# A change to a kernel

A Trainium2 kernel in raw Bass. Each change is traced through the code before it is run; then its result is given, and at the end why.

## The inputs

From the reference program:

~~~python
D_MODEL = 1024
BATCH = 1
SEQ = 256
DEPTH = 2
A_HEADS = 4
A_HEAD_DIM = 128
D_A = A_HEADS * A_HEAD_DIM
CHUNK = 128
B_GROUPS = 4
D_B = D_MODEL - D_A
B_CONV = 3
D_IN_AB = 2 * D_A + 3 * D_B
D_RNN = D_MODEL
LRU_HEADS = 8
LRU_HEAD_DIM = D_RNN // LRU_HEADS
C_CONV = 4
LRU_C = 8.0
N_GROUPS = 4
EXPERTS_PER_GROUP = 8
N_EXPERTS = N_GROUPS * EXPERTS_PER_GROUP
TOP_K = 2
D_EXPERT = 512
MOE_BLOCK = 128
N_EVEN = (DEPTH + 1) // 2
N_ODD = DEPTH // 2
EPS = 1e-6
POOL_WINDOWS = (2, 4, 8, 16)
POOL_GROUPS = len(POOL_WINDOWS)
POOL_GROUP_DIM = D_MODEL // 8
POOL_DIM = POOL_GROUPS * POOL_GROUP_DIM
POOL_WMAX = max(POOL_WINDOWS)
HEAD_DIM = 64
N_Q_HEADS = D_MODEL // 128
N_KV_HEADS = 2
GQA_GROUP = N_Q_HEADS // N_KV_HEADS
ATTN_DIM = N_Q_HEADS * HEAD_DIM
KV_DIM = N_KV_HEADS * HEAD_DIM
WINDOW = 128
BLOCK = 128
ROPE_THETA = 500000.0
ROT_DIM = HEAD_DIM // 4
N_BRANCHES = 2
IN_DIM = POOL_DIM + ATTN_DIM + 2 * KV_DIM + N_BRANCHES * D_MODEL
D_FF = 2816
def setup_inputs(seed=0):
    out = dict(first_inputs(seed))
    for name, value in second_inputs(seed + 1).items():
        if name != "x":
            out[name + "_2"] = value
    return out
def setup_inputs(seed=0):
    import zlib
    import numpy as np
    out = dict(_drawn_inputs(seed))
    spreads = {}
    factors = {'c_b_a': 8.0,
     'c_b_x': 5.849,
     'moe_b_rg': 4.089,
     'q_norm_2': 8.0,
     'k_norm_2': 8.0,
     'sinks_2': 46.118}
    for name, (base, spread) in spreads.items():
        noise = np.random.default_rng([zlib.crc32(name.encode()), seed]).standard_normal(out[name].shape)
        drawn = base * np.exp(spread * noise) if base else spread * noise
        out[name] = __import__('jax').numpy.asarray(drawn.astype(out[name].dtype))
    for name, factor in factors.items():
        out[name] = (out[name] * factor).astype(out[name].dtype)
    return out
~~~

## The kernel

This version passes the check below. Parts that the changes do not touch are left out, as marked.

~~~python
import numpy as np
import concourse.bass as bass
from concourse import mybir
from concourse.alu_op_type import AluOpType as ALU
F32 = mybir.dt.float32
I32 = mybir.dt.int32
BF16 = mybir.dt.bfloat16
F32R = mybir.dt.float32r
ACTF = mybir.ActivationFunctionType
X = mybir.AxisListType.X
P = 128
D = 1024
KD = D // P
T = 256
TT = T // P
# ... lines 16 to 18 left out
N_GROUPS, PER_GROUP = 4, 8
N_EXP = N_GROUPS * PER_GROUP
D_EXP = 512
FE = D_EXP // P
CAP = 32
QUAD = P // CAP
QUADS = N_EXP // QUAD
D_FF = 2816
GF = 2
# ... lines 28 to 36 left out
RING = 6
CHUNK = 256
RING_F = KD * CHUNK
EXP_F = KD * D_EXP
WORK_F = 8320
SCRATCH_F = 10080
def constant_table():
    i = np.arange(P)
    parts = [("ident", np.eye(P)), ("ones", np.ones((P, P))), ("mean", np.full((P, P), 1.0 / D))]
# ... lines 46 to 48 left out
    parts.append(("iota", np.tile(np.arange(CAP, dtype=np.float64), (P, 1))))
    parts.append(("rank_g", np.tile(N_GROUPS - np.arange(N_GROUPS), (P, 1))))
    parts.append(("rank_e", np.tile(N_EXP - np.arange(N_EXP), (P, 1))))
# ... lines 52 to 57 left out
    parts.append(("rcount", np.tile(cnt.reshape(1, -1), (P, 1))))
# ... lines 59 to 61 left out
    where, at = {}, 0
    for name, v in parts:
        where[name] = (at, v.shape[1])
        at += v.shape[1]
    return where, np.concatenate([v for _, v in parts], axis=1).astype(np.float32)
def small_layout():
    cols = [("norm_mix_g", 2 * KD), ("norm_ffn_g", 2 * KD), ("norm_final_g", KD),
# ... lines 69 to 73 left out
    where, at = {}, 0
    for name, n in cols:
        where[name] = (at, n)
        at += n
    return where, at
def dense_chunks():
    def cols(n, l, c0, w=CHUNK):
        return lambda f: of_rows(f(n, l)[:, c0:c0 + w])
# ... lines 82 to 85 left out
    def heads_of(n, l):
        return lambda f: f(n, l).swapaxes(0, 1).reshape(P, -1)
# ... lines 88 to 96 stand in the diff
    ffn_order = [("g", 0), ("u", 0), ("g", 1), ("u", 1)]
    for n in range(N_GRP):
        ffn_order += [("d", n)] + ([("g", n + 2), ("u", n + 2)] if n + 2 < N_GRP else [])
    for l in range(2):
        for s, w in ((f"f1{l}", "w_ffn1"), (f"m{l}", None), (f"f2{l}", "w_ffn2")):
# ... lines 102 to 108 stand in the diff
            chunks += [((s, "wp", c), cols("w_pool_branch_2", l, c * 512, 512), False) for c in range(2)]
            chunks += [((s, "wa", c), attn_rows("w_attn_branch_2", l, c * 512), False) for c in range(2)]
            chunks += [((s, 13 + c), cols("w_out_2", l, c * CHUNK), True) for c in range(4)]
    return chunks
class Signal:
    def __init__(self, nc, name, known, step=1):
        self.sem, self.step, self.n = nc.alloc_semaphore(name), step, 0
        self.name, self.known, self.at = name, known.get(name), {}
    def up(self, *event):
        self.n += self.step
        self.at[event] = self.n
        return self.sem
    def value(self, event):
        return self.step if self.known is None else self.known[event]
class Waiting:
    def __init__(self, e):
        self.e, self.seen = e, {}
    def wait_ge(self, signal, *event):
        value = signal.value(event)
        if self.seen.get(signal.name, 0) < value:
            self.seen[signal.name] = value
            self.e.wait_ge(signal.sem, value)
def build(nc, a, out, known):
    G, V, S, TE = nc.gpsimd, nc.vector, nc.scalar, nc.tensor
    PE, ACT, DVE, POOL, SP = (Waiting(e) for e in (nc.tensor, nc.scalar, nc.vector, nc.gpsimd, nc.sync))
    mm = nc.tensor.matmul
    signals = []
    def signal(name, step=1):
        s = Signal(nc, name, known, step)
        signals.append(s)
        return s
    products = signal("products")
    rounded = signal("rounded")
    acted = signal("acted")
    remainder = signal("remainder")
    vec = signal("vec")
    pooled = signal("pooled")
    consts_loaded, small_loaded, rows_loaded = (signal(n, 16) for n in ("consts_loaded", "small_loaded", "rows_loaded"))
    x_loaded = [signal(f"x{i}_loaded", 16) for i in range(2)]
    routers_loaded, ws_loaded, stored = (signal(n, 16) for n in ("routers_loaded", "ws_loaded", "stored"))
# ... lines 149 to 154 stand in the diff
    n_const = sum(n for _, n in cw.values())
    base = (nc.sbuf_base + 63) // 64 * 64
# ... lines 157 to 162 left out
    def k_view(ap, n):
        return ap.rearrange("p (k n) -> p k n", n=n)
    consts, _ = place("consts", n_const)
    small, _ = place("small", n_small)
    xflat, _ = place("xT", KD * T)
    hflat, _ = place("hT", KD * T)
    xT, hT = k_view(xflat, T), k_view(hflat, T)
    work, work_at = place("work", WORK_F)
    rinv, _ = place("rinv", T + 8)
    root_inverse, rinv, of_token = rinv, rinv[:, 0:T], rinv[:, T:T + TT]
    both = [place(n, KD)[0] for n in ("gain_both", "gain_squared")]
    most_tokens, _ = place("most_tokens", 2, I32)
    zeros, _ = place("zeros", 256, F32)
    zeros = nc.alloc_sbuf_tensor_at("zeros16", [P, 512], BF16, offset=_)[:, :]
    probe, _ = place("probe", 1)
    n_route = KD * (N_GROUPS + N_EXP)
    routers, _ = place("routers", 2 * n_route)
# ... lines 180 to 193 left out
    scratch, _ = place("scratch", SCRATCH_F, F32, ring3_at + 16 * GF * T)
    ps = nc.alloc_psum_tensor("ps", [P, 8, 512], F32)
    bank = [ps[:, b, :] for b in range(8)]
    again_done = {(l, tag): (nc.alloc_semaphore(f"pe_{tag}{l}"), nc.alloc_semaphore(f"act_{tag}{l}"),
# ... lines 198 to 207 left out
    def view(m, at, n, w=T):
        return m[:, at:at + n * w].rearrange("p (k t) -> p k t", k=n)
# ... lines 210 to 267 left out
    chunks = dense_chunks()
    order = [key for key, _, _ in chunks]
    place_of = {key: n % RING for n, key in enumerate(order)}
# ... lines 271 to 277 stand in the diff
        if key[1] == "d":
            return ap[:, f * D:(f + 1) * D]
        return k_view(ap, CHUNK)[:, :, f * P:(f + 1) * P]
    def half_of(key, f, j):
        ap = w_halves[turn[key] % 2][j][:, f * D:(f + 1) * D]
        return ap if key[1] == "d" else k_view(ap, P)
# ... lines 284 to 289 left out
    before = dict(zip(STAGES, ["in"] + STAGES))
    GAIN = {"ab": small_of("norm_mix_g", 0, KD), "moe0": small_of("norm_ffn_g", 0, KD),
# ... lines 292 to 305 left out
    def x_event(s, q):
        p = before[s]
        if p == "in":
            return (x_loaded[q // 2],)
        return (vec, "mx", int(p[3]), QUADS - 1, q) if p.startswith("moe") else (vec, "x", p, q)
    def over_tiles(row):
        return row.unsqueeze(1).to_broadcast([P, 2, T])
    def seq(ins, *event):
        ins.then_inc(vec.up(*event), 1)
        DVE.e.wait_ge(vec.sem, vec.n)
        DVE.seen[vec.name] = vec.n
    def pool_seq(ins, *event):
        ins.then_inc(pooled.up(*event), 1)
# ... lines 319 to 324 stand in the diff
    N_MATRIX = 2 * QUADS * RING
# ... lines 326 to 332 stand in the diff
                break
            if taken[n] not in spare or len(taken) <= N_MATRIX - 9:
                taken.append(taken[n])
        last, after = {}, []
        for n, where in enumerate(taken):
            after.append(last.get(where))
            last[where] = n
        return taken, after, last
    PLACES = [places(l) for l in range(2)]
    def matrix_event(l, pr, s):
        ring, i = PLACES[l][0][pr * RING + s]
        at = {"a": 0, "b": 3, "x": 6}[ring] + i
        return (expert_ring + extra)[at], (matrix_loaded + extra_loaded)[at]
    FURTHER = [expert_ring[0:3] + expert_ring[4:6] + [extra[EXTRA[l][1][0] // 2]] for l in range(2)]
    def read_by(l, n):
        pr, s = divmod(n, RING)
        return ("gu", l, pr, s // 2) if s < 4 else ("down", l, pr)
    def last_of(l, *where):
        return read_by(l, PLACES[l][2][where])
    PT_BANK = (0, 1, 4, 5, 6, 7)
    BRANCH_BANK = ((2, 3, 0, 1), (4, 5, 6, 7))
    def pe_program(_):
        emptied = [()] * 8
        def claim(b, *by):
# ... lines 357 to 362 stand in the diff
            return mm(o, w[1], x[0], start=False, stop=stop, **kw)
        def square_mean(s, b):
            claim(b, acted, "rms", s)
            PE.wait_ge(vec if s in ("ab", "lru") else pooled, "ss", s)
            mm(bank[b][:, 0:T], C("mean"), square_sum[:, 0:T], start=True, stop=False)
            ins = mm(bank[b][:, 0:T], C("mean"), square_sum[:, T:2 * T], start=False, stop=True)
# ... lines 369 to 377 left out
        def tile_products(key, b, ready, x=h_halves, ks=range(KD)):
            w = weights(key)
            for f in range(2):
                PE.wait_ge(remainder, key, f)
                for n, k in enumerate(ks):
                    PE.wait_ge(*ready(k))
                    ins = triple(bank[b][:, f * T:(f + 1) * T], [v[:, f, k, :] for v in w],
                                 [v[:, k, :] for v in x], n == 0, n == KD - 1)
                ins.then_inc(products.up(key, f), 1)
        def token_products(key, b, s):
            w = weights(key)
            PE.wait_ge(remainder, key, 1)
            for tt in range(TT):
                for k in range(KD):
                    PE.wait_ge(remainder, "h", s, k)
                    ins = triple(bank[b][:, tt * CHUNK:(tt + 1) * CHUNK],
                                 [h[:, k, tt * P:(tt + 1) * P] for h in h_halves],
                                 [v[:, :, k, :] for v in w], k == 0, k == KD - 1)
            ins.then_inc(products.up(key, 1), 1)
        def h_of(s):
            return lambda k: (remainder, "h", s, k)
# ... lines 399 to 426 left out
        def sums_of_tokens(s, q):
# ... lines 428 to 433 left out
            x = k_view(square_sum, T) if q == 2 else pair(squares_of_moe, 3)
            for tt in range(TT):
                for j in range(2):
                    ins = mm(bank[5 * tt][:, 0:1], x[:, j, tt * P:(tt + 1) * P], C("mean")[:, 0:1],
                             start=q == 2 and j == 0, stop=q == 3 and j == 1)
# ... lines 439 to 447 stand in the diff
            for j, b in enumerate((3, 4, 5, 6, 7, 1, 3, 4)):
                claim(b, vec, *out_of[j])
                tile_products(("ab", 2 + j), b, h_of("ab"))
                if j == 1:
                    PE.wait_ge(vec, "ws", NA - 1)
                    claim(2, acted, "wsT")
# ... lines 454 to 466 left out
        def lru():
            wa, wx = (k_view(slot(("lru", n))[:, 0:KD * P], P) for n in ("c_w_a", "c_w_x"))
            def gates(g):
                for m in range(2):
                    claim(2 + m, acted, "tanh", g, m)
                    for f in range(2):
                        h = 2 * g + f
                        PE.wait_ge(vec, "xr", h)
                        ins = mm(bank[2 + m][:, f * T:(f + 1) * T], (wa, wx)[m][:, h, :], lru_xr[:, h, :], start=True, stop=True)
# ... lines 476 to 482 stand in the diff
                PE.wait_ge(dense_loaded[place_of["lru", n]], "lru", n)
            for j in range(4):
                if j < 2:
                    gates(j)
                elif j == 2:
# ... lines 488 to 490 left out
                tile_products(("lru", 4 + j), 4 + j, h_of("lru"))
            project("lru", 8, lambda k: (remainder, "gy", k // 2))
        def as_loaded(key, b, ready, x):
            w = k_view(slot(key), CHUNK)
            PE.wait_ge(dense_loaded[place_of[key]], *key)
            for f in range(2):
                for k in range(KD):
# ... lines 498 to 503 stand in the diff
                claim(1 + b, acted, "h_tok", l, b)
# ... lines 505 to 516 left out
            mm(b7[:, 2 * N_EXP:3 * N_EXP], C("ones"), chosen[:, 1, :], start=False, stop=True).then_inc(
# ... lines 518 to 531 left out
        def gate_up(pr, m, matrix, ks=range(KD)):
            half = D_EXP // 2
            for k in ks:
                for x in range(2):
                    w = k_view(matrix[x], D_EXP)
                    for hf in range(2):
                        c = (2 * x + hf) * CAP
                        ins = mm(bank[2 + pr][c:c + CAP, m * half:(m + 1) * half],
                                 xs[:, k, (2 * pr + x) * CAP:(2 * pr + x + 1) * CAP],
                                 w[:, k, hf * half:(hf + 1) * half], start=k == 0, stop=k == KD - 1)
            return ins
        def down_pair(pr, matrix, fs=range(FE)):
# ... lines 544 to 561 left out
        def quad(l, qd):
# ... lines 563 to 567 left out
            claim(5, acted, "spread", l, qd)
            PE.wait_ge(vec, "pick_g", l, qd)
            transposes(5, pick_g).then_inc(products.up("pickT", l, qd), 1)
            PE.wait_ge(acted, "xs", l, qd)
            PE.wait_ge(vec, "xs", l, qd)
# ... lines 573 to 578 stand in the diff
                        PE.wait_ge(event, l, 2 * qd + pr, 2 * m + x)
                        matrix.append(where)
                    if 2 * qd + pr + m == 0:
                        gate_up(pr, m, matrix, range(KD // 2)).then_inc(products.up("gu", l, 0, 0, "half"), 1)
                        gate_up(pr, m, matrix, range(KD // 2, KD)).then_inc(products.up("gu", l, 0, 0), 1)
                        continue
                    gate_up(pr, m, matrix).then_inc(products.up("gu", l, 2 * qd + pr, m), 1)
# ... lines 586 to 595 left out
                matrix = []
                for x in range(2):
                    where, event = matrix_event(l, 2 * qd + pr, 4 + x)
                    PE.wait_ge(event, l, 2 * qd + pr, 4 + x)
                    matrix.append(where)
                down_pair(pr, matrix).then_inc(products.up("down", l, 2 * qd + pr), 1)
            PE.wait_ge(acted, "y", l, qd)
            PE.wait_ge(vec, "y", l, qd)
            PE.wait_ge(acted, "spread", l, qd)
# ... lines 605 to 610 stand in the diff
                for x in range(2):
                    PE.wait_ge(tail_loaded[x][f], l)
                ins = down_pair(pr, [where for where, _ in matrix], [f])
            ins.then_inc(products.up("down", l, LAST_PAIR), 1)
        def again(l, most):
            with TE.If(most > CAP):
                TE.wait_ge(vec.sem, vec.value(("mx", l, QUADS - 1, 3)))
# ... lines 618 to 620 left out
        def further(l, tag, passes):
            fp, fa, fv, fm, _ = again_done[l, tag]
            with TE.Fori(0, passes) as p:
                with TE.Fori(0, QUADS) as g:
# ... lines 625 to 631 left out
                    for pr in range(2):
# ... lines 633 to 635 left out
                        gate_up(pr, 1, FURTHER[l][2:4]).then_inc(fp, 1)
# ... lines 637 to 642 left out
                    for q, b in enumerate((5, 0, 1, 4)):
                        ins = combine(b, q)
                    ins.then_inc(fp, 1)
                    TE.wait_ge(fv, it * 14 + 14)
# ... lines 647 to 653 stand in the diff
                    square_mean(s, 3)
            def down(g):
# ... lines 656 to 672 left out
            PE.wait_ge(vec, "zeros")
# ... lines 674 to 779 left out
        if key in (("ab", 0), ("ab", 1)) or (key[0][0] == "m" and key[1] in (0, 1, 2)):
# ... lines 781 to 784 left out
    def act_program(_):
# ... lines 786 to 791 left out
        def hi(key, halves=(0, 1)):
            ACT.wait_ge(dense_loaded[place_of[key]], *key)
            for f in halves:
                if turn[key] >= 2:
                    ACT.wait_ge(products, *used(halved[turn[key] - 2], f))
                if key[0] in ("lru", "f10"):
                    ACT.wait_ge(products, *last_of(0 if key[0] == "lru" else 1, "b", turn[key] % 2))
                S.copy(half_of(key, f, 0), tile_of(slot(key), key, f)).then_inc(rounded.up(key, f), 1)
        def square_for_tokens(s, q):
            if q == 0:
                table(ACTF.Sqrt)
            ACT.wait_ge(*x_event(s, q))
            S.activation(pair(squares_of_moe, q), pair(xT, q), ACTF.Square).then_inc(acted.up("sq", s, q), 1)
        def gained(s, q):
            ACT.wait_ge(*x_event(s, q))
            if s == "lru":
                ACT.wait_ge(products, *last_of(0, "b", 2))
            elif s == "f10":
                ACT.wait_ge(products, *last_of(1, "b", 2))
                ACT.wait_ge(vec, "gain_both")
            elif halves_free[s]:
                ACT.wait_ge(products, *halves_free[s])
# ... lines 814 to 819 stand in the diff
            elif s != "ab":
                ACT.wait_ge(products, "ms", before[s])
            for q in range(4):
                S.activation(pair(hT, q), pair(xT, q), ACTF.Square).then_inc(acted.up("sq", s, q), 1)
        def rms_later(s, b):
            ACT.wait_ge(products, "ms", s)
# ... lines 826 to 836 stand in the diff
            hi(("ab", 2))
            rms_later("ab", 0)
            hi(("ab", 3))
            ACT.wait_ge(vec, "rinv", "ab")
            for j in range(2):
                ACT.wait_ge(products, ("ab", j), 1)
                for tt in range(TT):
                    c = slice(j * CHUNK, (j + 1) * CHUNK)
                    ins = S.activation(v_tok_ab[:, tt, c], bank[1 + j][:, tt * CHUNK:(tt + 1) * CHUNK], ACTF.Gelu_apprx_tanh,
                                       scale=of_token[:, tt:tt + 1], accum_out=ab_stat[:, 2 * tt + j:2 * tt + j + 1])
                ins.then_inc(acted.up("v", j), 1)
            for j in range(2):
                hi(("ab", 4 + j))
                ACT.wait_ge(vec, "us", j)
                S.activation(pair(ab_y, j), pair(ab_y, j), ACTF.Gelu_apprx_tanh).then_inc(acted.up("u", j), 1)
# ... lines 852 to 861 left out
            S.activation(ab_stat[:, 8:10], ab_stat[:, 8:10], ACTF.Sqrt).then_inc(acted.up("std"), 1)
# ... lines 863 to 870 left out
        def project(s, first, ahead):
            after = after_of(s)
            for j in range(4):
                if j:
                    (gained if after in LATER else square_for_tokens)(after, j - 1)
                if j < len(ahead):
                    hi(ahead[j])
            (gained if after in LATER else square_for_tokens)(after, 3)
# ... lines 879 to 887 stand in the diff
            rms_later("lru", 3)
            hi(("lru", 3))
            def first_tap(j):
                ACT.wait_ge(vec, "xr_in", j)
                for c in (2 * j, 2 * j + 1):
                    ins = S.activation(lru_xr[:, c, :], lru_pad[:, c, 0:T], ACTF.Identity, bias=small_of("c_conv_b", c, 1),
                                       scale=small_of("c_conv_w", c, 1))
                ins.then_inc(acted.up("tap", j), 1)
            def gates(g):
# ... lines 897 to 916 left out
                S.activation(pair(lru_xr, g), pair(lru_ra, g), ACTF.Square).then_inc(acted.up("ra_squared", g), 1)
# ... lines 918 to 940 left out
        def moe(l):
# ... lines 942 to 947 left out
            for b in range(4):
                ACT.wait_ge(products, "h_tok", s, b)
                S.activation(h_tok[:, 4 * b * P:4 * (b + 1) * P], bank[1 + b], ACTF.Copy,
                             scale=of_token[:, b // 2:b // 2 + 1]).then_inc(acted.up("h_tok", l, b), 1)
# ... lines 952 to 954 left out
            S.activation(g, g, ACTF.Exp).then_inc(acted.up("exp_g", l), 1)
            ACT.wait_ge(vec, "second", l)
            S.activation(gmx[:, :, 4:5], gmx[:, :, 4:5], ACTF.Exp).then_inc(acted.up("exp_e", l), 1)
            if l == 0:
                ACT.wait_ge(vec, "lam")
                S.activation(lru_cst[:, 1, :], lru_cst[:, 2, :], ACTF.Exp).then_inc(acted.up("lam"), 1)
# ... lines 961 to 968 left out
        def quad(l, qd):
            ACT.wait_ge(products, "gather", l, qd, 0)
            if qd:
                ACT.wait_ge(products, "gu", l, 2 * qd - 1, 1)
# ... lines 973 to 977 left out
            for pr in range(2):
                ACT.wait_ge(products, "gu", l, 2 * qd + pr, 1)
# ... lines 980 to 987 stand in the diff
            with S.If(most > CAP):
                S.wait_ge(vec.sem, vec.value(("mx", l, QUADS - 1, 3)))
# ... lines 990 to 992 left out
        def further(l, tag, passes):
            fp, fa, fv, _, _ = again_done[l, tag]
            with S.Fori(0, passes) as p:
                with S.Fori(0, QUADS) as g:
# ... lines 997 to 1005 left out
                    S.copy(y_slots[:, 0:512], bank[6]).then_inc(fa, 1)
# ... lines 1007 to 1016 stand in the diff
            def hid_hi(n):
# ... lines 1018 to 1043 left out
        def rms_final():
            ACT.wait_ge(vec, "mean_of")
            S.activation(mean_of, mean_of, ACTF.Sqrt, bias=C("eps")).then_inc(acted.up("rms_final"), 1)
# ... lines 1047 to 1053 left out
        def heads_of(s, j):
            ACT.wait_ge(products, (s, j), 1)
            for tt in range(TT):
# ... lines 1057 to 1060 left out
                else:
                    S.activation(qk[:, tt, N_Q:U, :].rearrange("p u c -> p (u c)"), src[:, 0:P], ACTF.Copy,
                                 scale=of_token[:, tt:tt + 1])
# ... lines 1064 to 1121 left out
    def dve_program(_):
        def lo(key, halves=(0, 1)):
            for f in halves:
                DVE.wait_ge(rounded, key, f)
                V.tensor_tensor(half_of(key, f, 1), tile_of(slot(key), key, f), half_of(key, f, 0).bitcast(F32),
                                ALU.subtract).then_inc(remainder.up(key, f), 1)
        def lo_pair(event, halves, src, q):
            DVE.wait_ge(rounded, *event)
            V.tensor_tensor(pair(halves[1], q), pair(src, q), pair(halves[0], q).bitcast(F32),
                            ALU.subtract).then_inc(remainder.up(*event), 1)
        def less(s, q):
            for k in (2 * q, 2 * q + 1):
                DVE.wait_ge(rounded, "h", s, k)
                DVE.wait_ge(*x_event(s, q))
# ... lines 1136 to 1141 left out
        def add_to_x(s, q, b, scale):
# ... lines 1143 to 1145 left out
            V.scalar_tensor_tensor(xs_, bank[b], scale, xs_, ALU.mult, ALU.add).then_inc(vec.up("x", s, q), 1)
        def project(s, first, ahead, scale):
            for j in range(4):
# ... lines 1149 to 1154 left out
                else:
                    for k in (2 * j, 2 * j + 1):
                        DVE.wait_ge(vec, "x", s, j)
                        V.tensor_scalar(hT[:, k, :], xT[:, k, :], GAIN[after_of(s)][:, k:k + 1], None, ALU.mult).then_inc(
                            vec.up("h", after_of(s), k), 1)
        def entry():
            V.memset(zeros[:, :], 0.0).then_inc(vec.up("zeros"), 1)
            DVE.wait_ge(small_loaded)
            V.tensor_tensor(both[0], FINAL, small_of("ln_ffn1_2", 0, KD), ALU.mult).then_inc(vec.up("gain_both"), 1)
# ... lines 1164 to 1173 stand in the diff
                DVE.wait_ge(acted, "sq", "ab", q)
                seq(V.tensor_tensor(square_sum, square_sum, hflat[:, 2 * q * T:2 * (q + 1) * T], ALU.add),
                    *(("ss", "ab") if q == 3 else ()))
            V.memset(ab_gx[:, :, 0:PAD_B], 0.0).then_inc(vec.up("edge"), 1)
            lo(("ab", 2))
# ... lines 1179 to 1186 left out
            for j, b in enumerate((3, 4)):
# ... lines 1188 to 1190 left out
                if j == 0:
                    DVE.wait_ge(acted, "v", 1)
                    parts = ab_stat[:, 0:4].rearrange("p (a j) -> p a j", j=2)
# ... lines 1194 to 1241 left out
        def decay():
# ... lines 1243 to 1257 left out
            seq(V.tensor_scalar(lru_cst[:, 0, :], pol, 4.0, None, ALU.mult))
            seq(V.tensor_scalar(lru_cst[:, 1, :], pol, -4.0, None, ALU.mult))
# ... lines 1260 to 1268 stand in the diff
                DVE.wait_ge(acted, "sq", "lru", q)
                seq(V.tensor_tensor(square_sum, square_sum, hflat[:, 2 * q * T:2 * (q + 1) * T], ALU.add),
                    *(("ss", "lru") if q == 3 else ()))
            lo(("lru", 2))
# ... lines 1273 to 1415 left out
        def quad(l, qd):
# ... lines 1417 to 1430 left out
            if qd:
                DVE.wait_ge(products, "gu", l, 2 * qd - 1, 1)
            V.tensor_copy(xs[:, 4:8, :].rearrange("p k c -> p (k c)"), bank[1]).then_inc(vec.up("xs", l, qd), 1)
            for pr in range(2):
# ... lines 1435 to 1438 left out
                DVE.wait_ge(products, "hidT", l, qd, pr)
# ... lines 1440 to 1447 stand in the diff
            V.tensor_copy(y_slots[:, 512:1024], bank[7]).then_inc(vec.up("y", l, qd), 1)
            for q, b in enumerate((5, 0, 1, 4)):
# ... lines 1450 to 1453 left out
        def again(l, most):
            with V.If(most > CAP):
                V.wait_ge(vec.sem, vec.value(("mx", l, QUADS - 1, 3)))
# ... lines 1457 to 1459 left out
        def further(l, tag, passes):
            fp, fa, fv, _, shift = again_done[l, tag]
# ... lines 1462 to 1486 left out
        def final_squares():
            DVE.wait_ge(vec, "gain_squared")
            for k in range(KD):
                DVE.wait_ge(acted, "sq", "f10", k // 2)
# ... lines 1491 to 1496 left out
        def mean_final():
            DVE.wait_ge(acted, "rms", "f10")
# ... lines 1499 to 1501 left out
        def scale_final():
            DVE.wait_ge(acted, "rms_final")
            seq(V.reciprocal(rinv, mean_of))
            seq(V.tensor_tensor(rinv, rinv, rinv_final, ALU.mult), "rinv", "f10")
        def x_final():
            for k in range(KD):
                V.scalar_tensor_tensor(xT[:, k, :], xT[:, k, :], FINAL[:, k:k + 1], rinv_final, ALU.mult, ALU.mult).then_inc(
# ... lines 1509 to 1517 stand in the diff
                if n >= 2:
# ... lines 1519 to 1521 left out
                V.tensor_tensor(two(to), two(bank[b]), over_tiles(rinv), ALU.mult).then_inc(vec.up(kind, s, n), 1)
# ... lines 1523 to 1726 left out
    def sp_program(_):
# ... lines 1728 to 1730 left out
        def dense_load(n):
            key = order[n]
            if n >= RING:
                old = order[n - RING]
                if old in splits:
                    SP.wait_ge(remainder, old, 1)
                elif old in AS_LOADED:
                    SP.wait_ge(products, old, 1)
                elif old[0] == "lru":
                    SP.wait_ge(products, "gate", 3, 1)
                elif old[1] == "pool_w":
                    SP.wait_ge(products, "poolY", old[0])
                else:
                    SP.wait_ge(products, "branch", old[0], 0 if old[1] == "wp" else 1, 2 * old[2] + 1)
            s = dense_loaded[n % RING]
            s.n += 16
            sync.dma_start(dense_ring[n % RING], a["dense"][n]).then_inc(s.sem, 16)
            s.at[key] = s.n
        def matrix_source(l, pr, s):
            e, m = 2 * pr + s % 2 + l * N_EXP, s // 2
            return a[("moe_w_gate", "moe_w_up", "moe_w_down")[m]][e]
# ... lines 1752 to 1762 stand in the diff
                old = PLACES[l][1][n]
                if old == 0:
                    for i in range(2):
# ... lines 1766 to 1778 stand in the diff
        def next_chunks(l, first, last):
            for n in range(first, last):
                SP.wait_ge(products, *last_of(l, "x", n % RING // 2))
                s = dense_loaded[n % RING]
# ... lines 1783 to 1785 left out
        def again(l, most):
            with sync.If(most > CAP):
                sync.wait_ge(vec.sem, vec.value(("mx", l, QUADS - 1, 3)))
# ... lines 1789 to 1791 left out
        def further(l, tag, passes):
            fp, fa, fv, fm, _ = again_done[l, tag]
# ... lines 1794 to 1796 left out
            with sync.Fori(0, passes) as p:
                with sync.Fori(0, QUADS) as g:
# ... lines 1799 to 1804 left out
                            sync.dma_start(FURTHER[l][s], source(g * QUAD + 2 * pr + s % 2, s // 2)).then_inc(fm[s], 16)
                    sync.wait_ge(fv, it * 14 + 14)
# ... lines 1807 to 1816 stand in the diff
        load(ws_rows.rearrange("p h t -> p (h t)"), a["a_ws"], ws_loaded)
        load(small[:, n_cols:], a["small"][:, n_cols:], rows_loaded)
        for n in range(3, RING):
            dense_load(n)
# ... lines 1821 to 1823 left out
        for l in range(2):
# ... lines 1825 to 1828 left out
            for i, both in enumerate(EXTRA[l]):
                for d in both:
                    old = [k for k in order[:last] if place_of[k] == d][-1]
                    SP.wait_ge(products if old in AS_LOADED else remainder, old, 1)
                experts(l, 3 + i, 4 + i)
            SP.wait_ge(products, ("ab", 13) if l == 0 else ("lru", 11), 1)
            experts(l, 6, N_MATRIX)
            next_chunks(l, done, done + 2)
            SP.wait_ge(vec, "flag", l)
# ... lines 1838 to 1840 left out
            if l == 0:
                for i in range(3):
                    SP.wait_ge(products, *last_of(0, "a", i))
# ... lines 1844 to 1846 left out
        for q in range(4):
            SP.wait_ge(vec, "x", "f21", q)
# ... lines 1849 to 1859 left out
def lay_out(inputs):
# ... lines 1861 to 1863 left out
    parts = [col(f(n)) for n in ("norm_mix_g", "norm_ffn_g", "norm_final_g", "b_conv_w", "c_conv_w", "c_conv_b",
# ... lines 1865 to 1878 left out
    chunks = dense_chunks()
    dense = np.zeros((len(chunks), P, RING_F), np.float32)
    for i, (_, layout, _) in enumerate(chunks):
# ... lines 1882 to 1885 left out
def make(arrays, new_core):
    values = {}
    for _ in range(2):
        nc = new_core()
        aps = {n: nc.dram_tensor("in_" + n, v.shape, mybir.dt.from_np(v.dtype), kind="ExternalInput").ap()
               for n, v in arrays.items()}
        out = nc.dram_tensor("out", (P, KD * T), F32, kind="ExternalOutput").ap()
        values = build(nc, aps, out, values)
# ... lines 1894 to 1901 left out
~~~

## The check

Each version is built for the chip and then run in the instruction-level simulator with its race detector on. The run must end, and the outputs must be finite and agree with the reference within bounds. A version can fail by a data race, a semaphore race, a deadlock, NaN or inf, wrong values, a read of memory that it has not written, or a refusal by the build. The simulator fills memory that was never written with NaN and refuses most reads of bytes that still belong to an earlier tile.

## Change 1, to the kernel above

~~~diff
--- before.py
+++ after.py
@@ -88,9 +88,9 @@
     def attn_rows(n, l, c0):
         return lambda f: f(n, l)[:, c0:c0 + 512].reshape(2, 4, HD, 512).swapaxes(1, 2).reshape(P, -1)
     chunks = []
-    chunks += [(("ab", j), cols("ab_w_in", 0, c * CHUNK), True) for j, c in enumerate((2, 3, 0, 1, 6, 7, 8, 9, 4, 5))]
+    chunks += [(("ab", j), cols("ab_w_in", 0, c * CHUNK), j > 0) for j, c in enumerate((2, 3, 0, 1, 6, 7, 8, 9, 4, 5))]
     chunks += [(("ab", 10 + c), cols("ab_w_out", 0, c * CHUNK), True) for c in range(4)]
-    chunks += [(("lru", c), cols("c_w_in", 0, (4 + c) * CHUNK), True) for c in range(4)]
+    chunks += [(("lru", c), cols("c_w_in", 0, (4 + c) * CHUNK), c > 0) for c in range(4)]
     chunks += [(("lru", n), heads_of(n, 0), False) for n in ("c_w_a", "c_w_x")]
     chunks += [(("lru", 4 + c), cols("c_w_in", 0, c * CHUNK), True) for c in range(4)]
     chunks += [(("lru", 8 + c), cols("c_w_out", 0, c * CHUNK), c >= 2) for c in range(4)]
@@ -102,7 +102,7 @@
             if w:
                 for kind, g in ffn_order:
                     piece = rows(w + "_down_2", l, g) if kind == "d" else cols(w + "_gu_2", l, g * CHUNK + (D_FF if kind == "u" else 0))
-                    chunks.append(((s, kind, g), piece, True))
+                    chunks.append(((s, kind, g), piece, (s, kind, g) != ("f10", "g", 0)))
                 continue
             chunks += [((s, j), cols("w_in_2", l, c * CHUNK), True) for j, c in enumerate([2, 3, 4, 0, 1] + list(range(5, 13)))]
             chunks.append(((s, "pool_w"), heads_of("pool_w_2", l), False))
@@ -149,6 +149,7 @@
     dense_loaded = [signal(f"dense{s}_loaded", 16) for s in range(RING)]
     matrix_loaded = [signal(f"matrix{s}_loaded", 16) for s in range(RING)]
     tail_loaded = [[signal(f"tail{x}{f}_loaded", 16) for f in range(4)] for x in range(2)]
+    up_loaded = [[signal(f"up{x}{i}_loaded", 16) for i in range(2)] for x in range(2)]
     extra_loaded = [signal(f"extra{s}_loaded", 16) for s in range(3)]
     cw, _ = constant_table()
     sw, n_small = small_layout()
@@ -271,7 +272,9 @@
     halved = [key for key, _, split in chunks if split]
     turn = {key: n for n, key in enumerate(halved)}
     splits = set(halved)
-    AS_LOADED = [key for key, _, split in chunks if key in [("lru", 8 + c) for c in range(4)] and not split]
+    FIRST = {"ab": ("ab", 0), "lru": ("lru", 0), "f10": ("f10", "g", 0)}
+    AS_LOADED = [key for key, _, split in chunks
+                 if key in [*FIRST.values()] + [("lru", 8 + c) for c in range(4)] and not split]
     def slot(key):
         return dense_ring[place_of[key]]
     def tile_of(ap, key, f):
@@ -319,6 +322,7 @@
         POOL.e.wait_ge(pooled.sem, pooled.n)
     def pair(ap, q):
         return ap[:, 2 * q:2 * q + 2, :]
+    whole_h = view(work, 0, KD)
     def two(b):
         return b.rearrange("p (f t) -> p f t", f=2)
     EXTRA = [((2, 3), (4, 5), (0, 1)), ((4, 5), (0, 1), (2, 3))]
@@ -326,7 +330,7 @@
     LAST_PAIR = 2 * QUADS - 1
     def places(l):
         x3 = [("x", pair_of[0] // 2) for pair_of in EXTRA[l]]
-        spare = [("b", 0), ("b", 2), x3[0]]
+        spare = [("b", turn[("f10", "u", 0) if l else ("lru", 1)] % 2), ("b", 2), x3[0]]
         taken = [("a", i) for i in range(3)] + x3 + [("b", i) for i in range(3)]
         for n in range(N_MATRIX):
             if len(taken) == N_MATRIX:
@@ -357,6 +361,11 @@
             if emptied[b]:
                 PE.wait_ge(*emptied[b])
             emptied[b] = by
+        def keep_awake(n, b):
+            if emptied[b]:
+                PE.wait_ge(*emptied[b])
+            for _ in range(n):
+                mm(bank[b], zeros[:, 0:P], zeros[:, :], start=True, stop=True)
         def triple(o, w, x, start, stop, **kw):
             mm(o, w[0], x[0], start=start, stop=False, **kw)
             mm(o, w[0], x[1], start=False, stop=False, **kw)
@@ -439,9 +448,12 @@
                 if q == 3:
                     ins.then_inc(products.up("ms", s, tt), 1)
         def ab():
-            for j in range(2):
-                claim(1 + j, acted, "v", j)
-                token_products(("ab", j), 1 + j, "ab")
+            PE.wait_ge(vec, "zeros")
+            keep_awake(16, 7)
+            claim(1, acted, "v", 0)
+            first_token_products(("ab", 0), 1)
+            claim(2, acted, "v", 1)
+            token_products(("ab", 1), 2, "ab")
             PE.wait_ge(consts_loaded)
             square_mean("ab", 0)
             out_of = [("us", 0), ("us", 1), ("gc", 0), ("gc", 1), ("gx", 0), ("gx", 1), ("yb", 0), ("yb", 1)]
@@ -476,7 +488,10 @@
                     ins.then_inc(products.up("gate", g, m), 1)
             for j, b in enumerate((0, 1, 2, 0)):
                 claim(b, vec, "xr_in", j)
-                tile_products(("lru", j), b, h_of("lru"))
+                if j:
+                    tile_products(("lru", j), b, h_of("lru"))
+                else:
+                    first_products("lru", b)
                 if j == 1:
                     square_mean("lru", 3)
             for n in ("c_w_a", "c_w_x"):
@@ -498,6 +513,17 @@
                     PE.wait_ge(*ready(k))
                     ins = mm(bank[b][:, f * T:(f + 1) * T], w[:, k, f * P:(f + 1) * P], x[:, k, :], start=k == 0, stop=k == KD - 1)
                 ins.then_inc(products.up(key, f), 1)
+        def first_products(s, b):
+            as_loaded(FIRST[s], b, lambda k: (acted, "whole", s, k), whole_h)
+        def first_token_products(key, b):
+            w = k_view(slot(key), CHUNK)
+            PE.wait_ge(dense_loaded[place_of[key]], *key)
+            for tt in range(TT):
+                for k in range(KD):
+                    PE.wait_ge(acted, "whole", "ab", k)
+                    ins = mm(bank[b][:, tt * CHUNK:(tt + 1) * CHUNK], whole_h[:, k, tt * P:(tt + 1) * P], w[:, k, :],
+                             start=k == 0, stop=k == KD - 1)
+            ins.then_inc(products.up(key, 1), 1)
         def moe(l):
             s = f"moe{l}"
             for b in range(4):
@@ -573,6 +599,9 @@
             for pr in range(2):
                 claim(2 + pr, vec, "hid", l, qd, pr)
                 for m in range(2):
+                    if 2 * qd + pr == LAST_PAIR and m == 1:
+                        last_up(l, pr)
+                        continue
                     matrix = []
                     for x in range(2):
                         where, event = matrix_event(l, 2 * qd + pr, 2 * m + x)
@@ -605,6 +634,13 @@
             for q, b in enumerate((5, 0, 1, 4)):
                 claim(b, vec, "mx", l, qd, q)
                 combine(b, q).then_inc(products.up("comb", l, qd, q), 1)
+        def last_up(l, pr):
+            matrix = [matrix_event(l, LAST_PAIR, 2 + x) for x in range(2)]
+            for i in range(2):
+                for x in range(2):
+                    PE.wait_ge(up_loaded[x][i], l)
+                ins = gate_up(pr, 1, [where for where, _ in matrix], range(i * KD // 2, (i + 1) * KD // 2))
+            ins.then_inc(products.up("gu", l, LAST_PAIR, 1), 1)
         def last_down(l, pr):
             matrix = [matrix_event(l, LAST_PAIR, 4 + x) for x in range(2)]
             for f in range(FE):
@@ -647,7 +683,10 @@
         def ffn(s):
             def gate_up_of(g):
                 claim(2 * (g % 2), vec, "gate", s, g)
-                tile_products((s, "g", g), 2 * (g % 2), h_of(s))
+                if (s, "g", g) in AS_LOADED:
+                    first_products(s, 2 * (g % 2))
+                else:
+                    tile_products((s, "g", g), 2 * (g % 2), h_of(s))
                 claim(2 * (g % 2) + 1, vec, "up", s, g)
                 tile_products((s, "u", g), 2 * (g % 2) + 1, h_of(s))
                 if g == 0:
@@ -814,6 +853,13 @@
             for k in (2 * q, 2 * q + 1):
                 S.activation(h_halves[0][:, k, :], xT[:, k, :], ACTF.Copy, scale=GAIN[s][:, k:k + 1]).then_inc(
                     rounded.up("h", s, k), 1)
+        def whole(s):
+            for k in range(KD):
+                ACT.wait_ge(*x_event(s, k // 2))
+                if s == "f10":
+                    ACT.wait_ge(vec, "gain_both")
+                S.activation(whole_h[:, k, :], xT[:, k, :], ACTF.Copy, scale=GAIN[s][:, k:k + 1]).then_inc(
+                    acted.up("whole", s, k), 1)
         def squares(s):
             if s in hT_free:
                 ACT.wait_ge(*hT_free[s])
@@ -826,11 +872,11 @@
             n = T + TT if s in AS_COLUMNS else T
             S.activation(root[:, 0:n], bank[b][:, 0:n], ACTF.Sqrt, bias=C("eps")).then_inc(acted.up("rms", s), 1)
         def ab():
-            hi(("ab", 0))
             ACT.wait_ge(small_loaded)
+            whole("ab")
+            hi(("ab", 1))
             for q in range(4):
                 gained("ab", q)
-            hi(("ab", 1))
             ACT.wait_ge(consts_loaded)
             table(ACTF.Sqrt)
             squares("ab")
@@ -879,9 +925,10 @@
             if after in LATER:
                 squares(after)
         def lru():
+            whole("lru")
+            hi(("lru", 1))
             for q in range(4):
                 gained("lru", q)
-            hi(("lru", 1))
             table(ACTF.Sqrt)
             squares("lru")
             hi(("lru", 2))
@@ -980,8 +1027,6 @@
                 if qd:
                     ACT.wait_ge(vec, "hid", l, qd - 1, pr)
                 silu_of(pr).then_inc(acted.up("silu", l, qd, pr), 1)
-            if qd == QUADS - 1:
-                hi(("f10", "g", 0) if l else ("lru", 0))
             ACT.wait_ge(products, "down", l, 2 * qd + 1)
             S.copy(y_slots[:, 0:512], bank[6]).then_inc(acted.up("y", l, qd), 1)
         def again(l, most):
@@ -1007,10 +1052,12 @@
                     S.wait_ge(fv, it * 14 + 14)
         def ffn(s):
             if s == "f10":
+                whole(s)
+            hi((s, "u", 0))
+            if s == "f10":
                 for q in range(4):
                     gained(s, q)
                 squares(s)
-            hi((s, "u", 0))
             def silu(n):
                 ACT.wait_ge(vec, "gate", s, n)
                 S.activation(silu_f[n % 2], silu_f[n % 2], ACTF.Silu).then_inc(acted.up("silu", s, n), 1)
@@ -1164,10 +1211,9 @@
             V.tensor_tensor(both[1], FINAL, FINAL, ALU.mult).then_inc(vec.up("gain_squared"), 1)
             lambdas()
         def ab():
-            lo(("ab", 0))
+            lo(("ab", 1))
             for q in range(4):
                 less("ab", q)
-            lo(("ab", 1))
             DVE.wait_ge(acted, "sq", "ab", 1)
             seq(V.tensor_tensor(square_sum, hflat[:, 0:2 * T], hflat[:, 2 * T:4 * T], ALU.add))
             for q in (2, 3):
@@ -1260,9 +1306,10 @@
             seq(V.tensor_scalar(lru_cst[:, 4, :], small_of("c_b_a"), 0.5, None, ALU.mult))
             seq(V.tensor_scalar(lru_cst[:, 5, :], small_of("c_b_x"), 0.5, None, ALU.mult), "half_b")
         def lru():
+            lo(("lru", 1), (0,))
             for q in range(4):
                 less("lru", q)
-            lo(("lru", 1))
+            lo(("lru", 1), (1,))
             DVE.wait_ge(acted, "sq", "lru", 1)
             seq(V.tensor_tensor(square_sum, hflat[:, 0:2 * T], hflat[:, 2 * T:4 * T], ALU.add))
             for q in (2, 3):
@@ -1440,8 +1487,6 @@
                 if qd:
                     DVE.wait_ge(products, "down", l, 2 * (qd - 1) + pr)
                 V.tensor_copy(hidT[pr], bank[4][:, 0:2 * P]).then_inc(vec.up("hidT", l, qd, pr), 1)
-            if qd == QUADS - 1:
-                lo(("f10", "g", 0) if l else ("lru", 0))
             DVE.wait_ge(products, "down", l, 2 * qd + 1)
             if qd:
                 DVE.wait_ge(products, "comb", l, qd - 1, 3)
@@ -1509,9 +1554,12 @@
                     vec.up("x_final", k), 1)
         def ffn(s):
             if s == "f10":
+                lo((s, "u", 0), (0,))
                 for q in range(4):
                     less(s, q)
-            lo((s, "u", 0))
+                lo((s, "u", 0), (1,))
+            else:
+                lo((s, "u", 0))
             def scaled(kind, n):
                 b, to = 2 * (n % 2) + (kind == "up"), (silu_f if kind == "gate" else hid_f)[n % 2]
                 DVE.wait_ge(products, (s, kind[0], n), 1)
@@ -1752,11 +1800,11 @@
         def matrix(l, pr, s):
             dst, event = matrix_event(l, pr, s)
             sync.dma_start(dst, matrix_source(l, pr, s)).then_inc(event.up(l, pr, s), 16)
-        def piece(l, n, i, parts):
+        def piece(l, n, i, parts, said_by=None):
             pr, s = divmod(n, RING)
             dst, event = matrix_event(l, pr, s)
             c = slice(i * EXP_F // parts, (i + 1) * EXP_F // parts)
-            said = tail_loaded[s - 4][i].up(l) if parts == FE else event.up(l, pr, s, *(() if i == parts - 1 else (i,)))
+            said = said_by.up(l) if said_by else event.up(l, pr, s, *(() if i == parts - 1 else (i,)))
             sync.dma_start(dst[:, c], matrix_source(l, pr, s)[:, c]).then_inc(said, 16)
         def experts(l, first, last):
             for n in range(first, last):
@@ -1766,13 +1814,19 @@
                         SP.wait_ge(products, "gu", l, 0, 0, *(() if i else ("half",)))
                         for m in (n, n + 1):
                             piece(l, m, i, 2)
+                elif n == N_MATRIX - 4:
+                    for m in (n, n + 1):
+                        SP.wait_ge(products, *read_by(l, PLACES[l][1][m]))
+                    for i in range(2):
+                        for m in (n, n + 1):
+                            piece(l, m, i, 2, up_loaded[m % 2][i])
                 elif n == N_MATRIX - 2:
                     for m in (n, n + 1):
                         SP.wait_ge(products, *read_by(l, PLACES[l][1][m]))
                     for f in range(FE):
                         for m in (n, n + 1):
-                            piece(l, m, f, FE)
-                elif old != 1 and n != N_MATRIX - 1:
+                            piece(l, m, f, FE, tail_loaded[m % 2][f])
+                elif old != 1 and n not in (N_MATRIX - 3, N_MATRIX - 1):
                     if old is not None:
                         SP.wait_ge(products, *read_by(l, old))
                     matrix(l, n // RING, n % RING)
@@ -1807,10 +1861,10 @@
                     sync.sem_inc(turns, 1)
         n_cols = sw["a_ws_b"][0]
         load(small[:, 0:n_cols], a["small"][:, 0:n_cols], small_loaded)
-        dense_load(0)
         for i in range(2):
             c = slice(i * KD * T // 2, (i + 1) * KD * T // 2)
             load(xflat[:, c], a["x"][:, c], x_loaded[i])
+        dense_load(0)
         dense_load(1)
         load(consts, a["consts"], consts_loaded)
         dense_load(2)
~~~

### Trace

1. Hunks in order.
 - Chunk table: `("ab", 0)`, `("lru", 0)`, `("f10","g",0)` lose their split.
 - Four `up_loaded` semaphores are added.
 - `FIRST`, `AS_LOADED`, `whole_h = view(work, 0, KD)` (work columns 0..2047) and `spare` change.
 - `keep_awake` writes bank 7 from `zeros`.
 - PE: `first_products`, `first_token_products` and `last_up` replace three split products and one `gate_up`.
 - ACT: `whole`, with `hi` reordered and one removed from `quad`.
 - DVE: `lo` reordered and one removed from `quad`.
 - SP: `piece` gets `said_by`, matrices 92 and 93 go in halves, and `dense_load(0)` moves after x.

2. Ring release of the unsplit chunks. Could `dense_load` wait on a `remainder` event that no longer exists? `order[0]` is absent from `splits`, and the next test, `elif old in AS_LOADED`, waits `products, old, 1`. `first_token_products` raises `products.up(key, 1)` for ab; `as_loaded` raises `products.up(key, f)` for f 0 and 1 in lru and f10. The `AS_LOADED` test precedes `old[0] == "lru"`, so `("lru", 0)` takes it too.

3. Turns. Halved order is now ab 1..13 (turns 0..12), lru 1..3 (13..15), lru 4..7 (16..19), lru 10 and 11 (20, 21), then `("f10","u",0)` at 22. So lru 1 uses half 1 and f10 u 0 uses half 0. `hi` indexes with `turn[key] % 2` and waits `last_of(..., "b", turn[key] % 2)`. `spare` names b1 for l=0 and b0 for l=1, which matches.

4. `places` by hand. N_MATRIX = 2*8*6 = 96. Nine places cycle a0-2, x0-2, b0-2 until the length is 88, at n=78.
 - l=0: n=79 (b1) and 80 (b2) skip; 81, 82, 83 give 88, 89, 90; 84 (x0) skips; 85, 86, 87 give 91, 92, 93; 88, 89 give 94, 95.
 - l=1: 79 gives 88; 81, 82, 83 give 89..91; 85, 86 give 92, 93; 87 (b0) skips; 88, 89 give 94, 95.
 Both lists reach 96. Every late entry has an integer predecessor, so `read_by` never gets None.

5. Last pair, up matrices. n=92 is pr 15, s 2; n=93 is s 3. For l=0 the old users are 86 and 87, both `("gu", 14, 1)`; for l=1, 85 and 86, `gu 14,0` and `gu 14,1`. Is there a cycle, with SP waiting both before either load? Those products need only matrices up to 87, already issued, so no. Indices: `up_loaded[m % 2][i]` gives x=0 for 92 and 1 for 93; `last_up` takes s = 2 + x. Each half is 4096/2 = 2048 columns, which is k 0..3 or 4..7 of 512, exactly `range(i * KD // 2, ...)`. Values are 16 at l=0 and 32 at l=1, one DMA per increment of 16, so no semaphore is shared by two in flight.

6. The skip `n not in (N_MATRIX - 3, N_MATRIX - 1)` prevents a second load of 93 and 95. `tail_loaded[m % 2][f]` maps 94 to 0 and 95 to 1, the former s - 4. Does anything still wait the unraised `matrix_event` for (15, 2) and (15, 3)? The printed `quad` does `last_up(l, pr); continue` before those waits.

7. PSUM in `last_up`: start at k=0, stop at k=7 across the two calls, same quadrants 32c as before, with the m=0 groups already closed. The Trainium skill says `first_mm` clears bits, not data, so the left half of the bank survives.

8. `keep_awake(16, 7)`: `zeros` is [P, 512] BF16 and the output is 512 fp32, one bank. `PE.wait_ge(vec, "zeros")` precedes it, after `V.memset(zeros[:, :], 0.0)`. `emptied[7]` is empty and nobody reads bank 7 before PE's later starting product; matmuls complete in program order.

9. ab by hand. ACT waits `small_loaded`, then `x_loaded[0]` for k 0..3 and `x_loaded[1]` for k 4..7, writes `whole_h` and raises `whole`. PE waits `dense_loaded[0]` and each `whole`, then writes bank 1 columns 0..255 for tt=0 and 256..511 for tt=1. The groups are closed one after the other. ACT then does `hi(("ab", 1))` and `gained`; DVE does `lo(("ab", 1))` and `less` in the same order; `token_products(("ab", 1))` has its events. No cycle.

10. lru and f10. ACT: whole, `hi` of both halves, gained. DVE: `lo` half 0, `less` x4, `lo` half 1. PE needs `whole` for the first product, then `remainder` f=0, h, f=1. Every DVE wait on `rounded` is met by an earlier ACT instruction. `silu_f` is written after `products (s, "g", 0), 1`, when `whole_h` has been read.

11. Removed `hi`/`lo` in `quad`. Their waits were the dense load, `used(halved[turn[key] - 2], f)`, the last "b" reader and `rounded`; all have their like in the `hi` and `lo` of `("lru", 1)` and `("f10","u",0)`. `FURTHER` uses `expert_ring[4:6]`, b1 included, which is lru 1's half. Could `hi` overwrite it during overflow passes? ACT's loop ends on `S.wait_ge(fv, it * 14 + 14)`, and `lru` on ACT comes later, assuming `again` is called inside the moe stage; the call itself is left out.

12. Does `whole("lru")` overwrite something live in `work`? It waits per pair on `mx` of the last quad, while later `combine` products may still read `y_slots`. The place of `y_slots`, `h_tok` and `lru_pad` is in lines left out, as is any write of `lru_pad`'s leading columns. In ab, the `ab_gx` edge memset waits only for `sq` events, and its place is left out too. `v_tok_ab` and the `lru_pad` data follow the first product, judging by their printed or named waits. No printed line puts an unordered access into columns 0..2047.

13. Operands: `slot` and `lru_xr` already feed an unrounded `mm` in `gates`, so an as-loaded slot against work data is the same kind of product. Full fp32 operands lose nothing against the three-product split. `place`'s default dtype is not printed, but 2048 columns lie within 8320.

14. Weighing. Indices, events and loading orders all close in the printed code. The riskiest new access is `whole_h` in `work`. Its read is ordered by `PE.wait_ge(acted, "whole", ...)` and its later reuse by the first product's `products` event; the neighbours in `work` remain unseen. The forecast is a pass, with a race over `work` as the leading alternative.

Verdict before the run: it passes the check (chance of passing: 73 in 100).

### Result

The version passed the check. It also gave the right result on a Trainium2 chip.

## Why change 1 passed

A near version failed with a semaphore race:

~~~text
SemaphoreRace: PE (I-2508) waits for semaphore $134 extra0_loaded >= 176, which can be met by SP (I-20100) (incremented it to 176) and also by SP (I-20102) (incremented it to 192): on hardware the wait may pass after either.
~~~

From that version to this one:

~~~diff
--- before.py
+++ after.py
@@ -150,4 +150,5 @@
     matrix_loaded = [signal(f"matrix{s}_loaded", 16) for s in range(RING)]
     tail_loaded = [[signal(f"tail{x}{f}_loaded", 16) for f in range(4)] for x in range(2)]
+    up_loaded = [[signal(f"up{x}{i}_loaded", 16) for i in range(2)] for x in range(2)]
     extra_loaded = [signal(f"extra{s}_loaded", 16) for s in range(3)]
     cw, _ = constant_table()
@@ -638,5 +639,5 @@
             for i in range(2):
                 for x in range(2):
-                    PE.wait_ge(matrix[x][1], l, LAST_PAIR, 2 + x, *(() if i else (0,)))
+                    PE.wait_ge(up_loaded[x][i], l)
                 ins = gate_up(pr, 1, [where for where, _ in matrix], range(i * KD // 2, (i + 1) * KD // 2))
             ins.then_inc(products.up("gu", l, LAST_PAIR, 1), 1)
@@ -1800,9 +1801,9 @@
             dst, event = matrix_event(l, pr, s)
             sync.dma_start(dst, matrix_source(l, pr, s)).then_inc(event.up(l, pr, s), 16)
-        def piece(l, n, i, parts):
+        def piece(l, n, i, parts, said_by=None):
             pr, s = divmod(n, RING)
             dst, event = matrix_event(l, pr, s)
             c = slice(i * EXP_F // parts, (i + 1) * EXP_F // parts)
-            said = tail_loaded[s - 4][i].up(l) if parts == FE else event.up(l, pr, s, *(() if i == parts - 1 else (i,)))
+            said = said_by.up(l) if said_by else event.up(l, pr, s, *(() if i == parts - 1 else (i,)))
             sync.dma_start(dst[:, c], matrix_source(l, pr, s)[:, c]).then_inc(said, 16)
         def experts(l, first, last):
@@ -1819,5 +1820,5 @@
                     for i in range(2):
                         for m in (n, n + 1):
-                            piece(l, m, i, 2)
+                            piece(l, m, i, 2, up_loaded[m % 2][i])
                 elif n == N_MATRIX - 2:
                     for m in (n, n + 1):
@@ -1825,5 +1826,5 @@
                     for f in range(FE):
                         for m in (n, n + 1):
-                            piece(l, m, f, FE)
+                            piece(l, m, f, FE, tail_loaded[m % 2][f])
                 elif old != 1 and n not in (N_MATRIX - 3, N_MATRIX - 1):
                     if old is not None:
~~~

The easiest place to break is the half-wise loading of the last pair's up matrices. SP issues `piece(l, m, i, 2, up_loaded[m % 2][i])` for both halves with no wait between, and PE starts on the first half under `PE.wait_ge(up_loaded[x][i], l)`. Each half of each matrix has its own semaphore, so each reaches 16 at l=0 and 32 at l=1 from one DMA.

The near version raised `event` for both halves, and PE waited on `matrix[x][1]` at the first half's value. For l=0, matrix 92 lies in extra 0. That place has ten earlier loads, 160 in all, so the halves raise it to 176 (I-20100) and 192 (I-20102), the two values in the message.

The rule comes from the message and from the Trainium skill's DMA page: a DMA's 16 engines add their increments independently, so a wait for the first of two transfers in flight on one semaphore can pass on the second's early increments. PE could then multiply columns not yet landed; no run of this kernel shown here does so on a chip. The halved loads under `old == 0` stay safe by another line: PE waits there only for the full value.

The trace in hindsight. The forecast was right. Step 5 decided it: it gave each half its own semaphore, 16 at l=0 and 32 at l=1, and concluded "no semaphore is shared by two in flight". The values recount correctly, as do the places 92 and 93 and their old readers in steps 4 and 5. One label in step 4 is false: `EXTRA[0]` begins with (2, 3), so for l=0 the skipped entry 84 is extra 1, not x0, and extra 0 is entry 86, which gives 92; the skip and the lists stand. Step 12 rested on left-out placements in `work`, and step 11 on the unseen call of `again`. The result settles the `work` doubt for the runs made; whether the overflow passes of step 11 ran is not printed.

To carry over. When one load is split into pieces that a consumer awaits one by one, check that each piece in flight has its own semaphore; an earlier value of a shared one does not say which piece landed.
